# A change to a kernel

A Trainium2 kernel in Tile. Each change is traced through the code before it is run; then its result is given, and at the end why.

## The inputs

From the reference program:

~~~python
D_MODEL = 1024
BATCH = 1
SEQ = 256
DEPTH = 1
HEAD_DIM = 64
MOBA_HEADS = 8
DSA_HEADS = 8
N_HEADS = MOBA_HEADS + DSA_HEADS
MIX_WIDTH = N_HEADS * HEAD_DIM
MOBA_WIDTH = MOBA_HEADS * HEAD_DIM
DSA_WIDTH = DSA_HEADS * HEAD_DIM
MOBA_BLOCK = 256
MOBA_TOPK = 3
IDX_HEADS = 4
IDX_DIM = 64
DSA_TOPK_MAX = 256
N_BUCKETS = 32
MAX_DISTANCE = 4096
PEER_HEADS = 8
PEER_NKEYS = 128
PEER_EXPERTS = PEER_NKEYS * PEER_NKEYS
PEER_DKEY = 256
PEER_TOPK = 16
Q_CHUNK = 128
T_CHUNK = 128
EPS = 1e-6
PROJ_SIZES = (MOBA_WIDTH, MOBA_WIDTH, MOBA_WIDTH, DSA_WIDTH, DSA_WIDTH, DSA_WIDTH,
              IDX_HEADS * IDX_DIM, IDX_DIM, IDX_HEADS)
PROJ_WIDTH = 3 * MOBA_WIDTH + 3 * DSA_WIDTH + IDX_HEADS * IDX_DIM + IDX_DIM + IDX_HEADS
kernel_name = 'hybrid_moba_dsa_peer_adaln'
_drawn_inputs = setup_inputs
def setup_inputs(seed: int = 0) -> dict:
    key = jax.random.key(seed)
    ks = jax.random.split(key, 14)
    f32 = jnp.float32
    nrm = lambda k, shape, s: jax.random.normal(k, shape, f32) * s
    return {
        'x': nrm(ks[0], (BATCH, SEQ, D_MODEL), 1.0),
        'c': nrm(ks[1], (BATCH, D_MODEL), 1.0),
        'w_ada': nrm(ks[2], (DEPTH, D_MODEL, 6 * D_MODEL), 0.5 * D_MODEL ** -0.5),
        'b_ada': nrm(ks[3], (DEPTH, 6 * D_MODEL), 0.02),
        'norm_attn': 1.0 + nrm(ks[4], (DEPTH, D_MODEL), 0.02),
        'norm_ffn': 1.0 + nrm(ks[5], (DEPTH, D_MODEL), 0.02),
        'w_in': nrm(ks[6], (DEPTH, D_MODEL, PROJ_WIDTH), D_MODEL ** -0.5),
        'w_out': nrm(ks[7], (DEPTH, MIX_WIDTH, D_MODEL), MIX_WIDTH ** -0.5),
        'rel_bias': nrm(ks[8], (N_HEADS, N_BUCKETS), 0.5),
        'peer_wq': nrm(ks[9], (DEPTH, D_MODEL, PEER_HEADS * PEER_DKEY), D_MODEL ** -0.5),
        'peer_subkeys': nrm(ks[10], (DEPTH, PEER_HEADS, 2, PEER_NKEYS, PEER_DKEY // 2), (PEER_DKEY // 2) ** -0.5),
        'peer_u': nrm(ks[11], (DEPTH, PEER_EXPERTS, D_MODEL), D_MODEL ** -0.5),
        'peer_v': nrm(ks[12], (DEPTH, PEER_EXPERTS, D_MODEL), PEER_HEADS ** -0.5),
        'norm_final': 1.0 + nrm(ks[13], (D_MODEL,), 0.02),
    }
def setup_inputs(seed=0):
    import zlib
    import numpy as np
    out = dict(_drawn_inputs(seed))
    spreads = {}
    factors = {'b_ada': 3.368, 'norm_attn': 6.521, 'norm_ffn': 6.376, 'norm_final': 2.739}
    for name, (base, spread) in spreads.items():
        noise = np.random.default_rng([zlib.crc32(name.encode()), seed]).standard_normal(out[name].shape)
        drawn = base * np.exp(spread * noise) if base else spread * noise
        out[name] = __import__('jax').numpy.asarray(drawn.astype(out[name].dtype))
    for name, factor in factors.items():
        out[name] = (out[name] * factor).astype(out[name].dtype)
    return out
~~~

## The kernel

This version passes the check below.

~~~python
from contextlib import ExitStack
import concourse.bass as bass
import concourse.tile as tile
from concourse import mybir
from concourse._compat import with_exitstack
FT = mybir.dt.float32
FR = mybir.dt.float32r
HT = mybir.dt.float16
BF = mybir.dt.bfloat16
U32 = mybir.dt.uint32
AF = mybir.ActivationFunctionType
OP = mybir.AluOpType
AX = mybir.AxisListType
T = 256
D = 1024
NK = 128
EPS = 1e-6
NEG = -1.0e30
SENT = -3.0e38
GSCALE = 32768.0
BUCKET_START = [0, 1, 2, 3, 4, 5, 6, 7, 8, 9, 10, 11, 12, 13, 14, 15, 16, 23, 32, 46, 64, 91, 128, 182]
CAND_N = [16 // (a + 1) for a in range(16)]
CAND_OFF = [sum(CAND_N[:a]) for a in range(16)]
NCAND = sum(CAND_N)
W_AT = {(1, 0): 6, (1, 1): 4, (0, 0): 0, (0, 1): 0}
W0BUFS = 12
XL_DVE = [1, 0, 1, 0, 1, 0, 1, 0]
@with_exitstack
def hybrid_kernel(ctx, tc, io, out, dbg=None):
    nc = tc.nc
    dbg = dbg or {}
    PS = bass.MemoryType.PSUM
    def pool(name, bufs=1, stack=ctx, **kw):
        return stack.enter_context(tc.tile_pool(name=name, bufs=bufs, **kw))
    cst = pool("cst")
    st = pool("st")
    hx = pool("hx")
    psum = pool("psum", space=PS)
    def bank(tag, bufs=1):
        return psum.tile([128, 512], FT, tag=tag, name=tag, bufs=bufs)
    def bank_a():
        return bank("pa", 2)
    def bank_b():
        return bank("pb", 2)
    pf_stack = ctx.enter_context(ExitStack())
    pf = pool("pf", stack=pf_stack)
    EARLY = 4
    seq = [io["wqk"][3 + k] for k in range(EARLY)]
    seq += [io["wv"][0, k] for k in range(4)]
    seq += [io["wqk"][k] for k in range(3 + EARLY, 11)]
    seq += [io["wqk"][k] for k in range(3)]
    seq += [io["wv"][1, k] for k in range(4)]
    seq += [io["wqk"][k] for k in range(11, 19)]
    seq += [io["wo"][k] for k in range(8)]
    seq += [io["wq"][k] for k in range(16)]
    N_PRE = len(seq)
    seq += [io["U"][k] for k in range(NK)]
    N_U = len(seq)
    seq += [io["V"][:, k, :] for k in range(NK)]
    at = {"load": 0, "split": 0, "use": 0}
    raws, parts = {}, {}
    def raw_tile():
        return st.tile([128, 1024], FT, tag="raw", name="raw", bufs=4)
    def load_next():
        k = at["load"]
        raws[k] = raw_tile()
        nc.sync.dma_start(raws[k], seq[k])
        at["load"] += 1
    def lo_engine(k):
        if k >= N_U:
            return nc.vector
        if k >= N_PRE:
            return nc.vector if k - N_PRE >= 36 and k % 5 == 0 else nc.gpsimd
        return nc.vector if k % 8 == 7 else nc.gpsimd
    def split(raw, lo_eng, pl=None, bufs=3):
        pl = pl or st
        hi = pl.tile([128, 1024], FR, tag="hi", name="hi", bufs=bufs)
        nc.scalar.activation(hi, raw, AF.Copy)
        lo = pl.tile([128, 1024], FR, tag="lo", name="lo", bufs=bufs)
        lo_eng.tensor_tensor(lo, raw, hi[:].bitcast(FT), op=OP.subtract)
        return hi, lo
    def ahead(nload, nsplit):
        while at["load"] < min(at["use"] + nload, len(seq)):
            load_next()
        while at["split"] < min(at["use"] + nsplit, len(seq)):
            k = at["split"]
            parts[k] = split(raws.pop(k), lo_engine(k))
            at["split"] += 1
    def take():
        ahead(5, 3)
        at["use"] += 1
        return parts.pop(at["use"] - 1)
    def mm3(ps, lh, ll, rh, rl, first, last):
        nc.tensor.matmul(ps, lh, rh, start=first, stop=False)
        nc.tensor.matmul(ps, lh, rl, start=False, stop=False)
        nc.tensor.matmul(ps, ll, rh, start=False, stop=last)
    small = cst.tile([128, 72], FT, name="small")
    nc.sync.dma_start(small, io["small"])
    cT, bada = small[:, 0:8], small[:, 8:56]
    nat, nff = small[:, 56:64], small[:, 64:72]
    oh = pf.tile([32, 256], FT, name="oh")
    nc.sync.dma_start(oh, io["onehot"])
    rbT = pf.tile([32, 16], FT, name="rbT")
    nc.sync.dma_start(rbT, io["rbT"])
    start = ctx.enter_context(ExitStack())
    start.enter_context(tc.manual_schedule())
    w0_stack = ctx.enter_context(ExitStack())
    w0 = pool("w0", stack=w0_stack)
    xT = hx.tile([128, 8, T], FT, name="xT")
    def ada_load(part, c):
        w = pf.tile([128, 1024], FT, tag="wada", name="wada", bufs=2)
        nc.sync.dma_start(w, io["w_ada"][c * 128:(c + 1) * 128, part * 1024:(part + 1) * 1024])
        return w
    nc.sync.dma_start(xT[:, 0:4, :], io["xT"][:, 0:4, :])
    nc.sync.dma_start(xT[:, 4:8, :], io["xT"][:, 4:8, :])
    first_w = {}
    for part, half in ((1, 0), (1, 1), (0, 0), (0, 1)):
        for c in range(8):
            if c == W_AT[part, half]:
                load_next()
            w = first_w[part, half, c] = w0.tile([128, 512], FT, tag="wada", name="wada", bufs=W0BUFS)
            col = part * 1024 + half * 512
            nc.sync.dma_start(w, io["w_ada"][c * 128:(c + 1) * 128, col:col + 512])
    sc = cst.tile([128, 8], FT, name="sc")
    tc.keep_in_program_order(nc.scalar.preload_act_table_set("natural_log_exp_and_others"))
    nc.scalar.activation(sc, cT, AF.Exp, scale=-1.0)
    nc.vector.tensor_scalar(sc, sc, 1.0, None, op0=OP.add)
    nc.vector.reciprocal(sc, sc)
    nc.vector.tensor_tensor(sc, sc, cT, op=OP.mult)
    jp = pf.tile([128, 128], FT, name="jp")
    nc.gpsimd.iota(jp, pattern=[[1, 128]], base=0, channel_multiplier=-1,
                   allow_small_or_imprecise_dtypes=True)
    ident = cst.tile([128, 128], FT, name="ident")
    nc.vector.tensor_scalar(ident, jp, 0.0, None, op0=OP.is_equal)
    ones = cst.tile([128, 128], FT, name="ones")
    nc.vector.memset(ones, 1.0)
    epsc = cst.tile([128, 1], FT, name="epsc")
    nc.vector.memset(epsc, EPS)
    offs = cst.tile([128, 2, 16], BF, name="offs")
    for a in range(16):
        nc.gpsimd.memset(offs[:, 0, a:a + 1], float(CAND_OFF[a]))
        nc.gpsimd.memset(offs[:, 1, a:a + 1], float(CAND_OFF[a] - (CAND_OFF[a - 1] if a else 0)))
    iota = cst.tile([128, 128], HT, name="iota")
    nc.gpsimd.iota(iota, pattern=[[1, 128]], base=0, channel_multiplier=0, allow_small_or_imprecise_dtypes=True)
    iotab = cst.tile([128, 16], BF, name="iotab")
    nc.gpsimd.iota(iotab, pattern=[[1, 16]], base=0, channel_multiplier=0, allow_small_or_imprecise_dtypes=True)
    mod = cst.tile([128, 48], FT, name="mod")
    amul = cst.tile([128, 2, 8], FT, name="amul")
    def rsqrt_steps(ps, m, y, t, scale):
        nc.vector.tensor_scalar(m, ps, scale, EPS, op0=OP.mult, op1=OP.add)
        nc.scalar.activation(t, ps, AF.Ln, bias=epsc, scale=scale)
        nc.scalar.activation(y, t, AF.Exp, scale=-0.5)
        yield None
        nc.vector.scalar_tensor_tensor(t, m, -0.5, y, op0=OP.mult, op1=OP.mult)
        nc.vector.tensor_tensor(t, t, y, op=OP.mult)
        nc.vector.scalar_tensor_tensor(y, t, 1.5, y, op0=OP.add, op1=OP.mult)
        yield y
    def rows_rsqrt_steps(ps, n):
        r3 = [pf.tile([128, T], FT, tag="r3", name="r3", bufs=4) for _ in range(3)]
        return rsqrt_steps(ps[:, :T], *r3, 1.0 / n)
    def rows_rsqrt(ps, n):
        return list(rows_rsqrt_steps(ps, n))[1]
    def ada_step(acc, w, c):
        if c == 0:
            nc.vector.tensor_scalar(acc, w, sc[:, c:c + 1], None, op0=OP.mult)
        else:
            nc.vector.scalar_tensor_tensor(acc, w, sc[:, c:c + 1], acc, op0=OP.mult, op1=OP.add)
    def acc_tile():
        return pf.tile([128, 1024], FT, tag="acc", name="acc", bufs=2)
    def ada_sum(part):
        acc = acc_tile()
        for c in range(8):
            ada_step(acc, ada_load(part, c), c)
        return acc
    def ada_half(part, acc, half):
        p = bank("c1" if half else "c2")
        for q in range(4):
            nc.tensor.transpose(p[:, q * 128:(q + 1) * 128], acc[:, (half * 4 + q) * 128:(half * 4 + q + 1) * 128], ident)
        s = slice(part * 8 + half * 4, part * 8 + half * 4 + 4)
        nc.vector.tensor_reduce(mod[:, s], p.rearrange("p (q k) -> p q k", q=4), axis=AX.X, op=OP.add)
        nc.vector.tensor_tensor(mod[:, s], mod[:, s], bada[:, s], op=OP.add)
    def ada_cols(part, acc):
        for half in range(2):
            ada_half(part, acc, half)
    def square_sum(ms, x, c):
        sq = pf.tile([128, T], FT, tag="sq", name="sq", bufs=2)
        nc.scalar.activation(sq, x[:, c, :], AF.Square)
        nc.tensor.matmul(ms[:, :T], ones, sq, start=(c == 0), stop=(c == 7))
    def scaled(xa, rstd, which):
        for c in range(8):
            nc.vector.scalar_tensor_tensor(xa[:, c, :], xT[:, c, :], amul[:, which, c:c + 1], rstd, op0=OP.mult, op1=OP.mult)
            yield c
    def shifted(xa, c, part, hi, lo):
        sh = mod[:, part * 8 + c:part * 8 + c + 1]
        nc.scalar.activation(hi[:, c, :], xa[:, c, :], AF.Identity, bias=sh)
        nc.vector.scalar_tensor_tensor(lo[:, c, :], xa[:, c, :], sh, hi[:, c, :].bitcast(FT), op0=OP.add, op1=OP.subtract)
    def h_tiles():
        return (hx.tile([128, 8, T], FR, tag="hh", name="hh"), hx.tile([128, 8, T], FR, tag="hl", name="hl"))
    def busy(n):
        p = bank_b()
        for _ in range(n):
            nc.tensor.matmul(p[:, :128], ident, ones, start=True, stop=True)
    fps = bank("c2")
    nc.tensor.matmul(fps[:16, :256], rbT, oh, start=True, stop=True)
    fr = pf.tile([16, 384], FT, name="fr")
    nc.gpsimd.memset(fr, NEG)
    nc.scalar.activation(fr[:, :256], fps[:16, :256], AF.Copy)
    xa = pf.tile([128, 8, T], FT, tag="yl", name="xa")
    xh = pf.tile([128, 8, T], FR, tag="yh", name="xh")
    xl = w0.tile([128, 8, T], FR, name="xl")
    acc1, acc0 = acc_tile(), acc_tile()
    ms = bank("c0")
    shr = cst.tile([128, 8, 2], FR, name="shr")
    cols = cst.tile([128, EARLY], FT, name="cols")
    early_w = []
    hh, hl = h_tiles()
    def ada_first(part, half, c):
        ada_step((acc1 if part else acc0)[:, half * 512:half * 512 + 512], first_w[part, half, c], c)
    def early_split():
        k = len(early_w)
        early_w.append(split(raws.pop(k), lo_engine(k), w0, EARLY))
        at["split"] += 1
        at["use"] += 1
    def early_mm(k, half):
        hi, lo = early_w[k]
        for c in range(half * 4, half * 4 + 4):
            w = slice(c * 128, c * 128 + 128)
            mm3(early_ps[k][:, :T], hi[:, w], lo[:, w], xh[:, c, :], xl[:, c, :], c == 0, c == 7)
    def early_shift(k, half):
        hi, lo = early_w[k]
        for c in range(half * 4, half * 4 + 4):
            for j, wt in enumerate((hi, lo)):
                nc.tensor.matmul(early_ps[k][:, T:T + 2], wt[:, c * 128:c * 128 + 128], shr[:, c, :],
                                 start=(c == 0 and j == 0), stop=(c == 7 and j == 1))
    def xa_half(half):
        s = slice(half * 4, half * 4 + 4)
        m = slice(8 + half * 4, 12 + half * 4)
        nc.vector.scalar_tensor_tensor(amul[:, 0, s], mod[:, m], 1.0, nat[:, s], op0=OP.add, op1=OP.mult)
        for c in range(half * 4, half * 4 + 4):
            nc.vector.scalar_tensor_tensor(xa[:, c, :], xT[:, c, :], amul[:, 0, c:c + 1], rstd, op0=OP.mult, op1=OP.mult)
            nc.scalar.activation(xh[:, c, :], xa[:, c, :], AF.Copy)
            (nc.vector if XL_DVE[c] else nc.gpsimd).tensor_tensor(xl[:, c, :], xa[:, c, :], xh[:, c, :].bitcast(FT), op=OP.subtract)
    def sh_half(half):
        s = slice(half * 4, half * 4 + 4)
        nc.scalar.activation(shr[:, s, 0], mod[:, s], AF.Copy)
        nc.vector.tensor_tensor(shr[:, s, 1], mod[:, s], shr[:, s, 0].bitcast(FT), op=OP.subtract)
        for c in range(half * 4, half * 4 + 4):
            shifted(xa, c, 0, hh, hl)
    for c in range(8):
        square_sum(ms, xT, c)
    for c in range(4):
        ada_first(1, 0, c)
    rs = rows_rsqrt_steps(ms, D)
    next(rs)
    ada_first(1, 0, 4)
    rstd = next(rs)
    for c in range(5, 8):
        ada_first(1, 0, c)
    early_split()
    ada_half(1, acc1, 0)
    xa_half(0)
    for c in range(8):
        ada_first(1, 1, c)
    early_ps = [bank_b(), bank_b(), bank("c3"), bank("c0")]
    early_mm(0, 0)
    early_split()
    early_mm(1, 0)
    ada_half(1, acc1, 1)
    xa_half(1)
    early_mm(0, 1)
    early_mm(1, 1)
    for k in (2, 3):
        early_split()
        early_mm(k, 0)
        early_mm(k, 1)
    for c in range(8):
        ada_first(0, 0, c)
    ada_half(0, acc0, 0)
    sh_half(0)
    for k in range(EARLY):
        early_shift(k, 0)
    ahead(5, 2)
    for c in range(8):
        ada_first(0, 1, c)
    ada_half(0, acc0, 1)
    sh_half(1)
    for k in range(EARLY):
        early_shift(k, 1)
        nc.vector.tensor_reduce(cols[:, k:k + 1], early_ps[k][:, T:T + 2], axis=AX.X, op=OP.add)
    start.close()
    w0_stack.close()
    at_stack = ctx.enter_context(ExitStack())
    pa = pool("pa", stack=at_stack)
    dp = pool("dp", stack=at_stack, space=bass.MemoryType.DRAM)
    frd = dp.tile([16, 384], FT, name="frd")
    nc.sync.dma_start(frd, fr)
    bias = pa.tile([128, 16, T], FT, name="bias")
    fa = frd[:]
    for g in range(2):
        nc.sync.dma_start(bias[:, 8 * g:8 * g + 8, :],
                          bass.AP(tensor=fa.tensor, offset=fa.offset + 8 * g * 384, ap=[[1, 128], [384, 8], [1, T]]))
    def rev(ap):
        return ap.rearrange("p (g n) -> p g n", g=2)[:, :, ::-1]
    def evacuate(dst, ps, back, shift=None):
        src = rev(ps[:, :T]) if back else ps[:, :T].rearrange("p (g n) -> p g n", g=2)
        dst = dst.rearrange("p (g n) -> p g n", g=2)
        if shift is None:
            nc.scalar.activation(dst, src, AF.Copy)
        else:
            nc.scalar.activation(dst, src, AF.Identity, bias=shift)
    def proj(dst, back=False):
        hi, lo = take()
        ps = bank_a()
        for c in range(8):
            w = slice(c * 128, c * 128 + 128)
            mm3(ps[:, :T], hi[:, w], lo[:, w], hh[:, c, :], hl[:, c, :], c == 0, c == 7)
        evacuate(dst, ps, back)
    v = pa.tile([128, 2, 1024], FT, tag="v", name="v")
    yh = pf.tile([128, 8, T], FR, tag="yh", name="yh")
    yl = pf.tile([128, 8, T], FR, tag="yl", name="yl")
    smask = pa.tile([128, 384], FT, name="smask")
    SPANS = ((0, 256), (256, 128))
    def vproj(g):
        pv = [bank_a() for _ in range(2)]
        for k in range(4):
            hi, lo = take()
            for c2 in range(2):
                c = 2 * k + c2
                w = slice(c2 * 512, c2 * 512 + 512)
                for tt in range(2):
                    ts = slice(tt * 128, tt * 128 + 128)
                    mm3(pv[tt], hh[:, c, ts], hl[:, c, ts], hi[:, w], lo[:, w], c == 0, c == 7)
        for tt in range(2):
            nc.scalar.activation(v[:, tt, g * 512:(g + 1) * 512], pv[tt], AF.Copy)
    def queries(i):
        qT = pa.tile([128, T], FT, tag="qT", name="qT", bufs=3)
        kT = pa.tile([128, T], FT, tag="kT", name="kT", bufs=3)
        if 2 * i < EARLY:
            for k, dst in ((2 * i, qT), (2 * i + 1, kT)):
                evacuate(dst, early_ps[k], not k % 2, cols[:, k:k + 1])
        else:
            proj(qT, back=True)
            proj(kT)
        return qT, kT
    def softmax(i, qT, kT):
        out = []
        for hh2 in range(2):
            head = 2 * i + hh2
            r = slice(hh2 * 64, hh2 * 64 + 64)
            ps = bank_b()
            nc.tensor.matmul(ps[:, 0:256], qT[r, 128:256], kT[r, :], start=True, stop=True)
            nc.tensor.matmul(ps[:, 256:384], qT[r, 0:128], kT[r, 0:128], start=True, stop=True)
            s = pa.tile([128, 384], FT, tag="s", name="s", bufs=2)
            nc.vector.scalar_tensor_tensor(s[:, 0:256], ps[:, 0:256], 0.125, bias[:, head, :], op0=OP.mult, op1=OP.add)
            nc.vector.scalar_tensor_tensor(s[:, 256:384], ps[:, 256:384], 0.125, bias[:, head, 128:256],
                                           op0=OP.mult, op1=OP.add)
            if i >= 4:
                nc.vector.tensor_tensor(s, s, smask, op=OP.add)
            mx = pa.tile([128, 8], FT, tag="mx", name="mx", bufs=4)
            p = pa.tile([128, 384], FT, tag="p", name="p", bufs=5)
            for k, (a, n) in enumerate(SPANS):
                nc.vector.tensor_reduce(mx[:, k:k + 1], s[:, a:a + n], axis=AX.X, op=OP.max, negate=True)
                nc.scalar.activation(p[:, a:a + n], s[:, a:a + n], AF.Exp, bias=mx[:, k:k + 1], accum_out=mx[:, 2 + k:3 + k])
            nc.vector.reciprocal(mx[:, 4:6], mx[:, 2:4])
            for k, (a, n) in enumerate(SPANS):
                nc.vector.tensor_scalar(p[:, a:a + n], p[:, a:a + n], mx[:, 4 + k:5 + k], None, op0=OP.mult)
            out.append(p)
        return out
    def values(i, ps2):
        py = bank("c3")
        for hh2, p in enumerate(ps2):
            r = slice(hh2 * 64, hh2 * 64 + 64)
            pt = bank("c0" if hh2 == 0 else "c2")
            nc.tensor.transpose(pt[:, 0:128], p[:, 256:384], ident)
            nc.tensor.transpose(pt[:, 128:256], p[:, 0:128], ident)
            nc.tensor.transpose(pt[:, 256:384], p[:, 128:256], ident)
            pT = pa.tile([128, 384], FT, tag="pT", name="pT", bufs=2)
            nc.scalar.activation(pT, pt[:, :384], AF.Copy)
            hs = slice((2 * i + hh2) * 64, (2 * i + hh2) * 64 + 64)
            nc.tensor.matmul(py[r, 0:256], v[:, 0, hs], rev(pT[:, 0:256]), start=True, stop=False)
            nc.tensor.matmul(py[r, 128:256], v[:, 1, hs], pT[:, 383:255:-1], start=False, stop=True)
        nc.scalar.activation(yh[:, i, :], py[:, :T], AF.Copy)
        nc.vector.tensor_tensor(yl[:, i, :], py[:, :T], yh[:, i, :].bitcast(FT), op=OP.subtract)
    IX = {}
    def indexer():
        iq = [pa.tile([128, T], FT, name=f"iq{i}") for i in range(2)]
        for i in range(2):
            proj(iq[i], back=True)
        ik = pa.tile([128, T], FT, name="ik")
        proj(ik)
        IX.update(iq=iq, ik=ik)
    def indexer_norm():
        iq, ik = IX["iq"], IX["ik"]
        raw = pa.tile([128, 32], FT, name="iwraw")
        nc.sync.dma_start(raw, io["wiw"])
        wh = pa.tile([128, 32], FR, name="iwh")
        nc.scalar.activation(wh, raw, AF.Copy)
        wl = pa.tile([128, 32], FR, name="iwl")
        nc.vector.tensor_tensor(wl, raw, wh[:].bitcast(FT), op=OP.subtract)
        pw = bank_a()
        for c in range(8):
            w = slice(c * 4, c * 4 + 4)
            mm3(pw[:4, :T], wh[:, w], wl[:, w], hh[:, c, :], hl[:, c, :], c == 0, c == 7)
        iwT = pa.tile([4, T], FT, name="iwT")
        nc.scalar.activation(iwT.rearrange("p (g n) -> p g n", g=2), rev(pw[:4, :T]), AF.Copy, scale=0.5)
        IX["iwT"] = iwT
        sq = pf.tile([128, T], FT, tag="sq", name="sq", bufs=2)
        nc.scalar.activation(sq, ik, AF.Square)
        pm = bank("c1")
        nc.tensor.matmul(pm[:, :T], ones[:64, :], sq[:64, :], start=True, stop=True)
        nc.vector.tensor_tensor(ik, ik, rows_rsqrt(pm, 64), op=OP.mult)
    def indexer_top():
        iq, ik, iwT = IX["iq"], IX["ik"], IX["iwT"]
        pw2 = bank_a()
        for tt in range(2):
            nc.tensor.transpose(pw2[:, tt * 4:tt * 4 + 4], iwT[:, tt * 128:tt * 128 + 128], ident[:4, :4])
        iw = pa.tile([128, 8], FT, name="iw")
        nc.vector.tensor_copy(iw, pw2[:, :8])
        work = [pa.tile([128, 384], FT, name=f"wk{i}") for i in range(2)]
        nc.gpsimd.memset(work[0], 0.0)
        for (a, n), base in zip(SPANS, (255, 127)):
            nc.gpsimd.affine_select(work[0][:, a:a + n], work[0][:, a:a + n], pattern=[[-1, n]],
                                    compare_op=OP.is_ge, fill=SENT, base=base, channel_multiplier=-1)
        for h in range(4):
            ps = bank_b()
            r = slice((h % 2) * 64, (h % 2) * 64 + 64)
            nc.tensor.matmul(ps[:, 0:256], iq[h // 2][r, 128:256], ik[r, :], start=True, stop=True)
            nc.tensor.matmul(ps[:, 256:384], iq[h // 2][r, 0:128], ik[r, 0:128], start=True, stop=True)
            rel = pa.tile([128, 384], FT, tag="rel", name="rel", bufs=1)
            nc.scalar.activation(rel, ps[:, :384], AF.Relu)
            src, dst = work[h % 2], work[(h + 1) % 2]
            for (a, n), tt in zip(SPANS, (1, 0)):
                nc.vector.scalar_tensor_tensor(dst[:, a:a + n], rel[:, a:a + n], iw[:, tt * 4 + h:tt * 4 + h + 1],
                                               src[:, a:a + n], op0=OP.mult, op1=OP.add)
        cur = work[0]
        for rnd in range(8):
            m8 = pa.tile([128, 2, 8], FT, tag="m8", name="m8", bufs=2)
            nxt = work[(rnd + 1) % 2]
            for k, (a, n) in enumerate(SPANS):
                nc.vector.max(m8[:, k, :], cur[:, a:a + n])
                nc.vector.match_replace(nxt[:, a:a + n], m8[:, k, :], cur[:, a:a + n], SENT)
            cur = nxt
        nc.vector.tensor_scalar(smask, cur, SENT, NEG, op0=OP.not_equal, op1=OP.mult)
    QK, P = {}, {}
    def A(i):
        QK[i] = queries(i)
    def S(i):
        P[i] = softmax(i, *QK.pop(i))
    def B(i):
        values(i, P.pop(i))
    A(0); A(1)
    vproj(0)
    S(0)
    g1 = ada_sum(2)
    A(2); S(1); B(0); A(3); S(2); B(1)
    indexer()
    S(3); B(2)
    indexer_norm()
    ada_cols(2, g1)
    vproj(1)
    B(3)
    indexer_top()
    A(4); A(5); S(4)
    sc2 = ada_sum(4)
    A(6); S(5); B(4)
    A(7); S(6); B(5)
    ada_cols(4, sc2)
    S(7); B(6)
    nc.vector.scalar_tensor_tensor(amul[:, 1, :], mod[:, 32:40], 1.0, nff, op0=OP.add, op1=OP.mult)
    B(7)
    ms = bank("c0")
    for db in range(8):
        if db == 1:
            sh2 = ada_sum(3)
        if db == 6:
            ada_cols(3, sh2)
        hi, lo = take()
        ps = bank_a()
        for c in range(8):
            w = slice(c * 128, c * 128 + 128)
            mm3(ps[:, :T], hi[:, w], lo[:, w], yh[:, c, :], yl[:, c, :], c == 0, c == 7)
        nc.vector.scalar_tensor_tensor(xT[:, db, :], ps[:, :T], mod[:, 16 + db:17 + db], xT[:, db, :],
                                       op0=OP.mult, op1=OP.add)
        if db:
            square_sum(ms, xT, db - 1)
    square_sum(ms, xT, 7)
    subT = pa.tile([128, 16, NK], FT, tag="v", name="subT")
    nc.sync.dma_start(subT, io["subT"])
    xa = pf.tile([128, 8, T], FT, tag="yl", name="xa")
    hh, hl = h_tiles()
    for c in scaled(xa, rows_rsqrt(ms, D), 1):
        shifted(xa, c, 3, hh, hl)
    rt_stack = ctx.enter_context(ExitStack())
    rt = pool("rt", stack=rt_stack, side="right")
    def top16(x, vals, idx):
        nc.vector.max(vals[:, 0:8], x)
        nc.vector.max_index(idx[:, 0:8], vals[:, 0:8], x)
        nc.vector.match_replace(x, vals[:, 0:8], x, SENT)
        nc.vector.max(vals[:, 8:16], x)
        nc.vector.max_index(idx[:, 8:16], vals[:, 8:16], x)
    sv = rt.tile([128, 2, 16, 16], FT, name="sv")
    si = rt.tile([128, 2, 16, 16], U32, name="si")
    def scores(hp, qT):
        ps = bank_b()
        for tt in range(2):
            nc.tensor.matmul(ps[:, tt * 128:(tt + 1) * 128], qT[:, tt * 128:tt * 128 + 128], subT[:, hp, :],
                             start=True, stop=True)
        s = rt.tile([128, 2, NK], FT, tag="sk", name="sk", bufs=4)
        nc.scalar.activation(s.rearrange("p a n -> p (a n)"), ps[:, :T], AF.Copy)
        for tt in range(2):
            top16(s[:, tt, :], sv[:, tt, hp, :], si[:, tt, hp, :])
    def pq_tile():
        return pa.tile([128, T], FT, tag="qT", name="pq", bufs=3)
    ahead(5, 2)
    two = [take(), take()]
    pss = [bank_a(), bank_a()]
    for c in range(8):
        w = slice(c * 128, c * 128 + 128)
        for (hi, lo), ps in zip(two, pss):
            mm3(ps[:, :T], hi[:, w], lo[:, w], hh[:, c, :], hl[:, c, :], c == 0, c == 7)
    pq = []
    for ps in pss:
        pq.append(pq_tile())
        nc.scalar.activation(pq[-1], ps[:, :T], AF.Copy)
    for hp in range(16):
        if hp < 14:
            pq.append(pq_tile())
            proj(pq[-1])
        scores(hp, pq.pop(0))
    at_stack.close()
    pf_stack.close()
    i1T = cst.tile([128, T], FT, name="i1T")
    i2T = cst.tile([128, T], FT, name="i2T")
    ghT = cst.tile([128, T], FT, name="ghT")
    glT = cst.tile([128, T], FT, name="glT")
    sides = []
    def route(tt):
        cand = rt.tile([128, 8, NCAND], FT, tag="cand", name="cand")
        sif = rt.tile([128, 16, 16], FT, tag="sif", name="sif")
        cv = rt.tile([128, 8, 16], FT, tag="cv", name="cv")
        cp = rt.tile([128, 8, 16], U32, tag="cp", name="cp")
        svh = sv[:, tt].rearrange("p (h q) k -> p h q k", q=2)
        def cands():
            for a in range(8):
                n = CAND_N[a]
                nc.vector.tensor_tensor(cand[:, :, CAND_OFF[a]:CAND_OFF[a] + n], svh[:, :, 1, 0:n],
                                        svh[:, :, 0, a:a + 1].to_broadcast([128, 8, n]), op=OP.add)
            nc.vector.tensor_tensor(cand[:, :, CAND_OFF[8]:NCAND], svh[:, :, 0, 8:16],
                                    svh[:, :, 1, 0:1].to_broadcast([128, 8, 8]), op=OP.add)
            nc.vector.tensor_copy(sif, si[:, tt])
        sides.append((cands, 2.2))
        for h in range(8):
            sides.append((lambda h=h: top16(cand[:, h, :], cv[:, h, :], cp[:, h, :]), 0.8))
        def gates():
            e = rt.tile([128, 8, 16], FT, tag="e", name="e")
            z = rt.tile([128, 8], FT, tag="z", name="z")
            nc.vector.tensor_tensor(e, cv, cv[:, :, 0:1].to_broadcast([128, 8, 16]), op=OP.subtract)
            nc.scalar.activation(e, e, AF.Exp)
            nc.vector.tensor_reduce(z, e, axis=AX.X, op=OP.add)
            nc.vector.reciprocal(z, z)
            nc.vector.scalar_tensor_tensor(e, e, GSCALE, z[:, :, None].to_broadcast([128, 8, 16]), op0=OP.mult, op1=OP.mult)
            st8["e"] = e
        sides.append((gates, 1.0))
        st8 = {}
        def gatesT():
            p = bank("c0")
            nc.tensor.transpose(p[:, :128], st8["e"].rearrange("p h k -> p (h k)"), ident)
            ts = slice(tt * 128, tt * 128 + 128)
            g16 = rt.tile([128, 128], HT, tag="g16", name="g16")
            nc.vector.tensor_copy(g16, p[:, :128])
            nc.vector.tensor_copy(ghT[:, ts], g16)
            nc.vector.tensor_tensor(glT[:, ts], p[:, :128], ghT[:, ts], op=OP.subtract)
        def big(name):
            return rt.tile([128, 8, 16, 16], BF, tag="big", name=name, bufs=2)
        def bk(x):
            return x[:, :, :, None].to_broadcast([128, 8, 16, 16])
        def ba(x):
            return x[:, :, None, :].to_broadcast([128, 8, 16, 16])
        def dec0():
            sih = sif.rearrange("p (h q) k -> p h q k", q=2)
            c = rt.tile([128, 8, 16], BF, tag="cb", name="cb")
            nc.vector.tensor_copy(c, cp)
            d0 = rt.tile([128, 8, 16], BF, tag="d0", name="d0")
            nc.vector.tensor_copy(d0[:, :, 0:1], sih[:, :, 0, 0:1])
            nc.vector.tensor_tensor(d0[:, :, 1:16], sih[:, :, 0, 1:16], sih[:, :, 0, 0:15], op=OP.subtract)
            x1 = rt.tile([128, 8, 16], BF, tag="x1", name="x1")
            nc.vector.tensor_copy(x1, sih[:, :, 1, :])
            st8.update(c=c, d0=d0, x1=x1)
        def dec1():
            st8["ge"] = ge = big("ge")
            nc.vector.tensor_tensor(ge, bk(st8["c"]), offs[:, 0, None, None, :].to_broadcast([128, 8, 16, 16]), op=OP.is_ge)
        def red(name, m):
            r = rt.tile([128, 8, 16], FT, tag=name, name=name)
            nc.vector.tensor_reduce(r, m, axis=AX.X, op=OP.add)
            return r
        def dec2():
            m = big("m")
            nc.vector.tensor_tensor(m, st8["ge"], ba(st8["d0"]), op=OP.mult)
            st8["i1"] = red("i1", m)
        def dec3():
            m = big("m")
            nc.vector.tensor_tensor(m, st8["ge"], offs[:, 1, None, None, :].to_broadcast([128, 8, 16, 16]), op=OP.mult)
            o = red("o", m)
            b = rt.tile([128, 8, 16], BF, tag="b", name="b")
            nc.vector.tensor_tensor(b, st8["c"], o, op=OP.subtract)
            st8["b"] = b
        def dec4():
            eq = big("eq")
            nc.vector.tensor_tensor(eq, bk(st8["b"]), iotab[:, None, None, :16].to_broadcast([128, 8, 16, 16]), op=OP.is_equal)
            m = big("m")
            nc.vector.tensor_tensor(m, eq, ba(st8["x1"]), op=OP.mult)
            st8["i2"] = red("i2", m)
        def dec5():
            ts = slice(tt * 128, tt * 128 + 128)
            for nm, dst in (("i1", i1T), ("i2", i2T)):
                p = bank("c0")
                nc.tensor.transpose(p[:, :128], st8[nm].rearrange("p h k -> p (h k)"), ident)
                nc.vector.tensor_copy(dst[:, ts], p[:, :128])
        sides.extend([(dec0, 0.6), (dec1, 2.5), (gatesT, 0.6), (dec2, 4.0), (dec3, 4.2), (dec4, 6.5), (None, 3.0), (dec5, 0.5)])
    route(0)
    route(1)
    SPL = 96
    sa_pool = pool("sa")
    storeA = sa_pool.tile([128, SPL, T], FT, name="storeA")
    sb_pool = None
    ph_stack = ctx.enter_context(ExitStack())
    ph = pool("phu", stack=ph_stack)
    J0 = 36
    gdone = 0
    spend = 0.0
    def pieces(j0, j1):
        if j0 < SPL:
            yield storeA, j0, j0, min(j1, SPL)
        if j1 > SPL:
            yield storeB, max(j0, SPL) - SPL, max(j0, SPL), j1
    done = 0
    def weights(g, j):
        t0 = 4 * g
        o = ph.tile([128, 3, 4, 128], HT, tag="oh", name="oh", bufs=2)
        w = bank_b()
        for q in range(4):
            t = t0 + q
            nc.vector.tensor_scalar(o[:, 0, q, :], iota, i1T[:, t:t + 1], None, op0=OP.is_equal)
            nc.vector.tensor_scalar(o[:, 1, q, :], iota, i2T[:, t:t + 1], ghT[:, t:t + 1], op0=OP.is_equal, op1=OP.mult)
            nc.vector.tensor_scalar(o[:, 2, q, :], iota, i2T[:, t:t + 1], glT[:, t:t + 1], op0=OP.is_equal, op1=OP.mult)
            qs = slice(q * 128, q * 128 + 128)
            nc.tensor.matmul(w[:, qs], o[:, 0, q, :], o[:, 1, q, :], start=True, stop=False)
            nc.tensor.matmul(w[:, qs], o[:, 0, q, :], o[:, 2, q, :], start=False, stop=True)
        wv = w.rearrange("p (q i) -> p i q", q=4)
        for s, a, lo_, hi_ in pieces(0, j):
            dst = s[:, a:a + hi_ - lo_, t0:t0 + 4]
            nc.vector.scalar_tensor_tensor(dst, wv[:, lo_:hi_, :], 1.0 / GSCALE, dst, op0=OP.mult, op1=OP.mult)
        for s, a, lo_, hi_ in pieces(j, 128):
            nc.scalar.activation(s[:, a:a + hi_ - lo_, t0:t0 + 4], wv[:, lo_:hi_, :], AF.Copy, scale=1.0 / GSCALE)
    def row(j):
        return storeA[:, j, :] if j < SPL else storeB[:, j - SPL, :]
    for j in range(128):
        spend += 2.4
        while sides and sides[0][1] <= spend:
            f, cost = sides.pop(0)
            spend -= cost
            if f:
                f()
        if j == J0:
            assert not sides
            rt_stack.close()
            sb_pool = pool("sb", side="right")
            storeB = sb_pool.tile([128, 128 - SPL, T], FT, name="storeB")
        while gdone < 64 and gdone < (j - J0 + 1) * 64 / (120 - J0):
            weights(gdone, j)
            gdone += 1
            done = 4 * gdone
        hi, lo = take()
        ps = bank_a()
        for c in range(8):
            w = slice(c * 128, c * 128 + 128)
            mm3(ps[:, :T], hi[:, w], lo[:, w], hh[:, c, :], hl[:, c, :], c == 0, c == 7)
        r = row(j)
        if done < T:
            nc.scalar.activation(r[:, done:], ps[:, done:T], AF.Gelu)
        if done:
            gt = ph.tile([128, T], FT, tag="gt", name="gt", bufs=2)
            nc.scalar.activation(gt[:, :done], ps[:, :done], AF.Gelu)
            nc.vector.tensor_tensor(r[:, :done], gt[:, :done], r[:, :done], op=OP.mult)
    ph_stack.close()
    ph = pool("phv", reuse_waits="tile")
    tc.keep_in_program_order(nc.scalar.preload_act_table_set("natural_log_exp_and_others"))
    acc = [bank(f"c{i}") for i in range(4)]
    x2 = hx.tile([128, 2, D], FT, tag="hh", name="x2")
    rows = hx.tile([128, 2, D], FT, tag="hl", name="rows")
    tail = []
    for j in range(128):
        r = row(j)
        wh = ph.tile([128, T], FR, tag="wh", name="wh", bufs=3)
        wl = ph.tile([128, T], FR, tag="wl", name="wl", bufs=3)
        nc.scalar.activation(wh, r, AF.Copy)
        nc.vector.tensor_tensor(wl, r, wh[:].bitcast(FT), op=OP.subtract)
        hi, lo = take()
        def vmm(tt, half, j=j, wh=wh, wl=wl, hi=hi, lo=lo):
            ts = slice(tt * 128, tt * 128 + 128)
            w = slice(half * 512, half * 512 + 512)
            mm3(acc[tt * 2 + half], wh[:, ts], wl[:, ts], hi[:, w], lo[:, w], j == 0, j == 127)
        if j < 125:
            for k in range(4):
                vmm(k // 2, k % 2)
        else:
            tail.append(vmm)
        if j in (5, 7):
            for tt in (j // 2 - 2,):
                for half in range(2):
                    p = bank_a()
                    for q in range(4):
                        nc.tensor.transpose(p[:, q * 128:(q + 1) * 128], xT[:, half * 4 + q, tt * 128:tt * 128 + 128], ident)
                    nc.scalar.activation(x2[:, tt, half * 512:half * 512 + 512], p, AF.Copy)
        if 4 <= j < 12:
            c = j - 4
            w = raw_tile()
            nc.sync.dma_start(w, io["w_ada"][c * 128:(c + 1) * 128, 5 * 1024:6 * 1024])
            if c == 0:
                nc.vector.tensor_scalar(rows[:, 0, :], w, sc[:, 0:1], None, op0=OP.mult)
            else:
                nc.vector.scalar_tensor_tensor(rows[:, 0, :], w, sc[:, c:c + 1], rows[:, 0, :], op0=OP.mult, op1=OP.add)
        if j == 12:
            b5 = raw_tile()[0:1, :]
            nc.sync.dma_start(b5, io["b_ada"][:, 5 * 1024:6 * 1024])
            nc.vector.tensor_tensor(rows[0:1, 0, :], rows[0:1, 0, :], b5, op=OP.add)
            for half in range(2):
                p = bank_a()
                nc.tensor.matmul(p, ones, rows[:, 0, half * 512:half * 512 + 512], start=True, stop=True)
                nc.scalar.activation(rows[:, 1, half * 512:half * 512 + 512], p, AF.Copy)
            nf = io["norm_final"]
            nc.sync.dma_start(rows[:, 0, :], bass.AP(tensor=nf.tensor, offset=nf.offset, ap=[[0, 128], [1, D]]))
    for k in range(4):
        for vmm in tail:
            vmm(k // 2, k % 2)
    for tt in range(2):
        o = raw_tile()
        sq2 = raw_tile()
        on = st.tile([128, 1024], FT, tag="hi", name="on", bufs=3)
        q = ph.tile([128, 8], FT, tag="q", name="q", bufs=2)
        for half in range(2):
            w = slice(half * 512, half * 512 + 512)
            nc.vector.tensor_tensor(o[:, w], acc[tt * 2 + half], rows[:, 1, w], op=OP.mult)
            nc.vector.tensor_tensor(o[:, w], o[:, w], x2[:, tt, w], op=OP.add)
            nc.scalar.activation(sq2[:, w], o[:, w], AF.Square, accum_out=q[:, half:half + 1])
            (nc.vector if half else nc.gpsimd).tensor_tensor(on[:, w], o[:, w], rows[:, 0, w], op=OP.mult)
        nc.vector.tensor_tensor(q[:, 2:3], q[:, 0:1], q[:, 1:2], op=OP.add)
        rs = list(rsqrt_steps(q[:, 2:3], q[:, 3:4], q[:, 4:5], q[:, 5:6], 1.0 / D))[1]
        for half in range(2):
            w = slice(half * 512, half * 512 + 512)
            if half:
                nc.vector.tensor_scalar(on[:, w], on[:, w], rs, None, op0=OP.mult)
                nc.sync.dma_start(out[tt * 128:tt * 128 + 128, w], on[:, w])
            else:
                nc.scalar.activation(on[:, w], on[:, w], AF.Copy, scale=rs)
                nc.scalar.dma_start(out[tt * 128:tt * 128 + 128, w], on[:, w])
def kernel(**inputs):
    import numpy as np
    import concourse.bacc as bacc
    from concourse.bass_utils import run_bass_kernel_spmd
    arrays = layout(inputs)
    nc = bacc.Bacc("TRN2", target_bir_lowering=False, num_devices=1)
    io = {n: nc.dram_tensor(n, a.shape, mybir.dt.from_np(a.dtype), kind="ExternalInput").ap() for n, a in arrays.items()}
    out = nc.dram_tensor("out_0_dram", (T, D), FT, kind="ExternalOutput").ap()
    with tile.TileContext(nc) as tc:
        hybrid_kernel(tc, io, out)
    r = run_bass_kernel_spmd(nc, [arrays], core_ids=[0])
    return np.asarray(r.results[0]["out_0_dram"]).reshape(1, T, D)
def layout(inputs):
    import numpy as np
    a = {n: np.asarray(v) for n, v in inputs.items()}
    def cols(w, idx):
        return w[:, idx].reshape(8, 128, -1).transpose(1, 0, 2).reshape(128, -1)
    w_in = a["w_in"][0]
    r = np.arange
    qk = [3072 + r(128), 3200 + r(128), np.concatenate([3328 + r(64)] * 2)]
    for base in (0, 1536):
        for i in range(4):
            qk += [base + 128 * i + r(128), base + 512 + 128 * i + r(128)]
    wv = [[cols(w_in[:, b:b + 512], r(512)).reshape(128, 4, 1024)[:, k] for k in range(4)] for b in (1024, 2560)]
    col = lambda v: v.reshape(-1, 128).T
    onehot = np.zeros((32, 256), np.float32)
    for m in range(256):
        onehot[max(b for b, d in enumerate(BUCKET_START) if d <= 255 - m), m] = 1.0
    res = {
        "xT": a["x"][0].T.reshape(8, 128, T).transpose(1, 0, 2),
        "small": np.concatenate([col(a["c"][0]), col(a["b_ada"][0]), col(a["norm_attn"][0]), col(a["norm_ffn"][0])], 1),
        "w_ada": a["w_ada"][0],
        "b_ada": a["b_ada"],
        "norm_final": a["norm_final"],
        "onehot": onehot,
        "rbT": a["rel_bias"].T,
        "wqk": np.stack([cols(w_in, i) for i in qk]),
        "wiw": cols(w_in, 3392 + r(4)),
        "wv": np.stack([np.stack(x) for x in wv]),
        "wo": np.stack([cols(a["w_out"][0], 128 * i + r(128)) for i in range(8)]),
        "wq": np.stack([cols(a["peer_wq"][0], 128 * i + r(128)) for i in range(16)]),
        "subT": a["peer_subkeys"][0].reshape(16, NK, 128).transpose(2, 0, 1),
        "U": a["peer_u"][0].reshape(NK, NK, 8, 128).transpose(1, 3, 2, 0).reshape(NK, 128, 1024),
        "V": a["peer_v"][0].reshape(NK, NK, D),
    }
    return {n: np.ascontiguousarray(v) for n, v in res.items()}
~~~

## The check

Each version is built for the chip and then run in the instruction-level simulator with its race detector on. The run must end, and the outputs must be finite and agree with the reference within bounds. A version can fail by a data race, a semaphore race, a deadlock, NaN or inf, wrong values, a read of memory that it has not written, or a refusal by the build. The simulator fills memory that was never written with NaN and refuses most reads of bytes that still belong to an earlier tile. Tile gives a tile its slot at its first write; tiles of one tag take their slots in the order in which the code first writes them, while other ready work may be reordered; a deadlock over slots is found when the kernel is built.

## Change 1, to the kernel above

~~~diff
--- before.py
+++ after.py
@@ -22,9 +22,13 @@
 CAND_N = [16 // (a + 1) for a in range(16)]
 CAND_OFF = [sum(CAND_N[:a]) for a in range(16)]
 NCAND = sum(CAND_N)
-W_AT = {(1, 0): 6, (1, 1): 4, (0, 0): 0, (0, 1): 0}
-W0BUFS = 12
-XL_DVE = [1, 0, 1, 0, 1, 0, 1, 0]
+W_AT = [(1, 0, 6), (1, 1, 0), (1, 1, 4), (0, 0, 0), (0, 0, 4)]
+W0BUFS = 16
+BUSY0 = 13
+BUSY1 = 10
+BUSY2 = 8
+XL_DVE = [1, 1, 1, 1, 1, 0, 1, 0]
+ADA_PE = {(1, 0): (0, 2, 4), (1, 1): (0, 1, 2, 3), (0, 0): (0, 1), (0, 1): (0, 1)}
 @with_exitstack
 def hybrid_kernel(ctx, tc, io, out, dbg=None):
     nc = tc.nc
@@ -116,11 +120,13 @@
     first_w = {}
     for part, half in ((1, 0), (1, 1), (0, 0), (0, 1)):
         for c in range(8):
-            if c == W_AT[part, half]:
+            if (part, half, c) in W_AT:
                 load_next()
             w = first_w[part, half, c] = w0.tile([128, 512], FT, tag="wada", name="wada", bufs=W0BUFS)
             col = part * 1024 + half * 512
             nc.sync.dma_start(w, io["w_ada"][c * 128:(c + 1) * 128, col:col + 512])
+    ones = cst.tile([128, 128], FT, name="ones")
+    nc.vector.memset(ones, 1.0)
     sc = cst.tile([128, 8], FT, name="sc")
     tc.keep_in_program_order(nc.scalar.preload_act_table_set("natural_log_exp_and_others"))
     nc.scalar.activation(sc, cT, AF.Exp, scale=-1.0)
@@ -132,8 +138,6 @@
                    allow_small_or_imprecise_dtypes=True)
     ident = cst.tile([128, 128], FT, name="ident")
     nc.vector.tensor_scalar(ident, jp, 0.0, None, op0=OP.is_equal)
-    ones = cst.tile([128, 128], FT, name="ones")
-    nc.vector.memset(ones, 1.0)
     epsc = cst.tile([128, 1], FT, name="epsc")
     nc.vector.memset(epsc, EPS)
     offs = cst.tile([128, 2, 16], BF, name="offs")
@@ -160,8 +164,8 @@
         return rsqrt_steps(ps[:, :T], *r3, 1.0 / n)
     def rows_rsqrt(ps, n):
         return list(rows_rsqrt_steps(ps, n))[1]
-    def ada_step(acc, w, c):
-        if c == 0:
+    def ada_step(acc, w, c, first):
+        if first:
             nc.vector.tensor_scalar(acc, w, sc[:, c:c + 1], None, op0=OP.mult)
         else:
             nc.vector.scalar_tensor_tensor(acc, w, sc[:, c:c + 1], acc, op0=OP.mult, op1=OP.add)
@@ -170,7 +174,7 @@
     def ada_sum(part):
         acc = acc_tile()
         for c in range(8):
-            ada_step(acc, ada_load(part, c), c)
+            ada_step(acc, ada_load(part, c), c, c == 0)
         return acc
     def ada_half(part, acc, half):
         p = bank("c1" if half else "c2")
@@ -183,7 +187,7 @@
         for half in range(2):
             ada_half(part, acc, half)
     def square_sum(ms, x, c):
-        sq = pf.tile([128, T], FT, tag="sq", name="sq", bufs=2)
+        sq = pf.tile([128, T], FT, tag="sq", name="sq", bufs=4)
         nc.scalar.activation(sq, x[:, c, :], AF.Square)
         nc.tensor.matmul(ms[:, :T], ones, sq, start=(c == 0), stop=(c == 7))
     def scaled(xa, rstd, which):
@@ -196,26 +200,56 @@
         nc.vector.scalar_tensor_tensor(lo[:, c, :], xa[:, c, :], sh, hi[:, c, :].bitcast(FT), op0=OP.add, op1=OP.subtract)
     def h_tiles():
         return (hx.tile([128, 8, T], FR, tag="hh", name="hh"), hx.tile([128, 8, T], FR, tag="hl", name="hl"))
-    def busy(n):
-        p = bank_b()
+    def busy(n, p=None):
+        p = p or bank_b()
         for _ in range(n):
-            nc.tensor.matmul(p[:, :128], ident, ones, start=True, stop=True)
-    fps = bank("c2")
-    nc.tensor.matmul(fps[:16, :256], rbT, oh, start=True, stop=True)
-    fr = pf.tile([16, 384], FT, name="fr")
-    nc.gpsimd.memset(fr, NEG)
-    nc.scalar.activation(fr[:, :256], fps[:16, :256], AF.Copy)
+            nc.tensor.matmul(p[:, :128], ones, ones, start=True, stop=True)
     xa = pf.tile([128, 8, T], FT, tag="yl", name="xa")
     xh = pf.tile([128, 8, T], FR, tag="yh", name="xh")
     xl = w0.tile([128, 8, T], FR, name="xl")
-    acc1, acc0 = acc_tile(), acc_tile()
+    acc0, acc1 = acc_tile(), acc_tile()
     ms = bank("c0")
     shr = cst.tile([128, 8, 2], FR, name="shr")
     cols = cst.tile([128, EARLY], FT, name="cols")
     early_w = []
     hh, hl = h_tiles()
-    def ada_first(part, half, c):
-        ada_step((acc1 if part else acc0)[:, half * 512:half * 512 + 512], first_w[part, half, c], c)
+    v = None
+    def vproj_steps(g):
+        pv = [bank_a() for _ in range(2)]
+        for k in range(4):
+            hi, lo = take()
+            for c2 in range(2):
+                c = 2 * k + c2
+                w = slice(c2 * 512, c2 * 512 + 512)
+                for tt in range(2):
+                    ts = slice(tt * 128, tt * 128 + 128)
+                    mm3(pv[tt], hh[:, c, ts], hl[:, c, ts], hi[:, w], lo[:, w], c == 0, c == 7)
+            yield None
+        for tt in range(2):
+            nc.scalar.activation(v[:, tt, g * 512:(g + 1) * 512], pv[tt], AF.Copy)
+    def ada_dve(part, half, *chunks):
+        for c in chunks:
+            ada_step((acc1 if part else acc0)[:, half * 512:half * 512 + 512], first_w[part, half, c], c,
+                     c == next(i for i in range(8) if i not in ADA_PE[part, half]))
+    def ada_pe(part, half):
+        p = bank("c3" if half else "c2")
+        chunks = ADA_PE[part, half]
+        row = pf.tile([1, 512], FT, tag="row", name="row", bufs=2)
+        for c in chunks:
+            nc.tensor.matmul(p[0:1, :], sc[:, c:c + 1], first_w[part, half, c], start=(c == chunks[0]), stop=(c == chunks[-1]))
+            yield None
+        nc.scalar.activation(row, p[0:1, :], AF.Copy)
+        yield None
+        for q in range(4):
+            w = slice(q * 128, q * 128 + 128)
+            nc.tensor.matmul(p[:, q:q + 1], row[:, w], ones[0:1, 0:1], start=(q == 0), stop=False, skip_group_check=True)
+        yield None
+        for q in range(4):
+            nc.tensor.matmul(p[:, q:q + 1], (acc1 if part else acc0)[:, (half * 4 + q) * 128:(half * 4 + q + 1) * 128],
+                             ones[:, 0:1], start=False, stop=(q == 3), skip_group_check=True)
+        s = slice(part * 8 + half * 4, part * 8 + half * 4 + 4)
+        nc.vector.tensor_tensor(mod[:, s], p[:, 0:4], bada[:, s], op=OP.add)
+        yield None
     def early_split():
         k = len(early_w)
         early_w.append(split(raws.pop(k), lo_engine(k), w0, EARLY))
@@ -236,53 +270,78 @@
         s = slice(half * 4, half * 4 + 4)
         m = slice(8 + half * 4, 12 + half * 4)
         nc.vector.scalar_tensor_tensor(amul[:, 0, s], mod[:, m], 1.0, nat[:, s], op0=OP.add, op1=OP.mult)
+        def low(c):
+            (nc.vector if XL_DVE[c] else nc.gpsimd).tensor_tensor(xl[:, c, :], xa[:, c, :], xh[:, c, :].bitcast(FT), op=OP.subtract)
         for c in range(half * 4, half * 4 + 4):
             nc.vector.scalar_tensor_tensor(xa[:, c, :], xT[:, c, :], amul[:, 0, c:c + 1], rstd, op0=OP.mult, op1=OP.mult)
             nc.scalar.activation(xh[:, c, :], xa[:, c, :], AF.Copy)
-            (nc.vector if XL_DVE[c] else nc.gpsimd).tensor_tensor(xl[:, c, :], xa[:, c, :], xh[:, c, :].bitcast(FT), op=OP.subtract)
+            if c % 4:
+                low(c - 1)
+        low(c)
     def sh_half(half):
         s = slice(half * 4, half * 4 + 4)
         nc.scalar.activation(shr[:, s, 0], mod[:, s], AF.Copy)
         nc.vector.tensor_tensor(shr[:, s, 1], mod[:, s], shr[:, s, 0].bitcast(FT), op=OP.subtract)
         for c in range(half * 4, half * 4 + 4):
             shifted(xa, c, 0, hh, hl)
-    for c in range(8):
+    a10, a11, a00, a01 = ada_pe(1, 0), ada_pe(1, 1), ada_pe(0, 0), ada_pe(0, 1)
+    busy(BUSY0)
+    for c in range(4):
         square_sum(ms, xT, c)
-    for c in range(4):
-        ada_first(1, 0, c)
+    next(a10)
+    for c in range(4, 8):
+        square_sum(ms, xT, c)
+    ada_dve(1, 0, 1, 3)
     rs = rows_rsqrt_steps(ms, D)
     next(rs)
-    ada_first(1, 0, 4)
+    ada_dve(1, 0, 5)
+    next(a10); next(a10); next(a10)
+    fps = bank("c1")
+    nc.tensor.matmul(fps[:16, :256], rbT, oh, start=True, stop=True)
+    fr = pf.tile([16, 384], FT, name="fr")
+    nc.gpsimd.memset(fr, NEG)
+    nc.scalar.activation(fr[:, :256], fps[:16, :256], AF.Copy)
     rstd = next(rs)
-    for c in range(5, 8):
-        ada_first(1, 0, c)
+    ada_dve(1, 0, 6, 7)
+    next(a10)
+    busy(BUSY1)
     early_split()
-    ada_half(1, acc1, 0)
+    next(a10)
+    next(a11)
     xa_half(0)
-    for c in range(8):
-        ada_first(1, 1, c)
-    early_ps = [bank_b(), bank_b(), bank("c3"), bank("c0")]
+    early_ps = [bank_b(), bank_b(), bank("c0"), bank("c1")]
     early_mm(0, 0)
     early_split()
+    next(a11); next(a11)
     early_mm(1, 0)
-    ada_half(1, acc1, 1)
+    next(a11); next(a11); next(a11)
+    busy(BUSY2, early_ps[3])
+    ada_dve(1, 1, 4, 5, 6, 7)
+    next(a11)
     xa_half(1)
     early_mm(0, 1)
     early_mm(1, 1)
-    for k in (2, 3):
-        early_split()
-        early_mm(k, 0)
-        early_mm(k, 1)
-    for c in range(8):
-        ada_first(0, 0, c)
-    ada_half(0, acc0, 0)
+    next(a00); next(a00)
+    early_split()
+    early_mm(2, 0)
+    early_mm(2, 1)
+    next(a00); next(a00)
+    ada_dve(0, 0, *range(2, 8))
+    early_split()
+    early_mm(3, 0)
+    early_mm(3, 1)
+    next(a00)
     sh_half(0)
     for k in range(EARLY):
         early_shift(k, 0)
-    ahead(5, 2)
-    for c in range(8):
-        ada_first(0, 1, c)
-    ada_half(0, acc0, 1)
+    next(a01); next(a01)
+    ahead(6, 2)
+    vg = vproj_steps(0)
+    next(vg)
+    next(a01); next(a01)
+    ada_dve(0, 1, *range(2, 8))
+    next(vg)
+    next(a01)
     sh_half(1)
     for k in range(EARLY):
         early_shift(k, 1)
@@ -321,17 +380,8 @@
     smask = pa.tile([128, 384], FT, name="smask")
     SPANS = ((0, 256), (256, 128))
     def vproj(g):
-        pv = [bank_a() for _ in range(2)]
-        for k in range(4):
-            hi, lo = take()
-            for c2 in range(2):
-                c = 2 * k + c2
-                w = slice(c2 * 512, c2 * 512 + 512)
-                for tt in range(2):
-                    ts = slice(tt * 128, tt * 128 + 128)
-                    mm3(pv[tt], hh[:, c, ts], hl[:, c, ts], hi[:, w], lo[:, w], c == 0, c == 7)
-        for tt in range(2):
-            nc.scalar.activation(v[:, tt, g * 512:(g + 1) * 512], pv[tt], AF.Copy)
+        for _ in vproj_steps(g):
+            pass
     def queries(i):
         qT = pa.tile([128, T], FT, tag="qT", name="qT", bufs=3)
         kT = pa.tile([128, T], FT, tag="kT", name="kT", bufs=3)
@@ -404,7 +454,7 @@
         iwT = pa.tile([4, T], FT, name="iwT")
         nc.scalar.activation(iwT.rearrange("p (g n) -> p g n", g=2), rev(pw[:4, :T]), AF.Copy, scale=0.5)
         IX["iwT"] = iwT
-        sq = pf.tile([128, T], FT, tag="sq", name="sq", bufs=2)
+        sq = pf.tile([128, T], FT, tag="sq", name="sq", bufs=4)
         nc.scalar.activation(sq, ik, AF.Square)
         pm = bank("c1")
         nc.tensor.matmul(pm[:, :T], ones[:64, :], sq[:64, :], start=True, stop=True)
@@ -449,7 +499,8 @@
     def B(i):
         values(i, P.pop(i))
     A(0); A(1)
-    vproj(0)
+    for _ in vg:
+        pass
     S(0)
     g1 = ada_sum(2)
     A(2); S(1); B(0); A(3); S(2); B(1)
~~~

### Trace

1. The hunks, in order.
- `W_AT` becomes a list of five points, so `load_next` runs five times in the preamble; `W0BUFS` 12 to 16; busy counts; `XL_DVE`; `ADA_PE`.
- `ones` memset moved up.
- `ada_step` takes `first`; `ada_sum` passes `c == 0`.
- Tag "sq" bufs 2 to 4, at both sites.
- `busy` uses `ones, ones` and an optional bank; the `fps` block moves to bank c1.
- `acc0, acc1` order of tile() calls swapped, tag "acc", bufs=2.
- New `vproj_steps`, `ada_dve`, `ada_pe` (banks c2, c3; tag "row").
- `low(c)` delayed by one chunk.
- The start sequence is rewritten; `early_ps` is pb, pb, c0, c1; `ahead(6, 2)`; two steps of `vg` move inside the manual schedule.
- `vproj` drains the generator; `vproj(0)` is replaced by draining `vg`.

2. Space in `w0`. Before: 12×2 KiB + xl 8 KiB + hi/lo 2×4×4 KiB = 64 KiB. After: 72 KiB. `pf` grows by 2 KiB ("sq") and 4 KiB ("row"). Other pools: st 40 KiB, hx 24 KiB, pf about 39 KiB, cst a few KiB. The start total is about 180 KiB of 208. In the attention phase `pa` holds bias 16, v 8, smask 1.5, qT/kT 6, s 3, p 7.5, pT 3, iq/ik 3, iwT 1, wk 3, rel 1.5, about 54 KiB; with rt about 23 KiB the total stays below 200 KiB. Both fit. PSUM tags stay pa 2, pb 2, c0 to c3: eight banks.

3. Generator counts. `ada_pe` yields len(chunks)+3 times. a10: 6 yields, called 1+3+1+1 = 6. a11: 7, called 1+2+3+1 = 7. a00: 5, called 2+2+1 = 5. a01: 5, called 2+2+1 = 5. Each final step, which reads `acc`, follows the last `ada_dve` of that half: (1,0) covers 1,3,5,6,7; (1,1) 4..7; (0,x) 2..7. `first` picks chunks 1, 4, 2, 2, each the first one issued. All eight chunks are summed once.

4. Accumulation in `ada_pe`. The row sum sits on partition 0, copied to `row`. The matmul with `row[:, w]` (K=1, M=128) writes column q; `start=(q == 0)` clears the bank's bits on all four quadrants, so q=1..3 overwrite, and the `acc` matmuls then add. The Trainium skill ("PSUM — Partial Sum Buffer") gives this idiom. No other start lands on c2 or c3 between. Column q, partition m equals half-column q·128+m, matching `bada`.

5. Banks. c2: a10 then a00; c3: a11 then a01; each earlier tile ends with its `mod` add before the next first write. c1: `fps` is copied to `fr`, then `busy(BUSY2, early_ps[3])` writes columns 0..127, overwritten by `early_mm(3, 0)` with start. c0: `ms` is released after the `Ln`. pb: BUSY0, BUSY1, then early_ps[0], [1]; busy tiles have no reader. One question is `p = p or bank_b()`, which takes a tile's truth value; the tile class is not printed.

6. Raw slots, bufs=4. Sync queue order: raw0 before (1,0,6), raw1 before (1,1,0), raw2 before (1,1,4), raw3 before (0,0,0), raw4 before (0,0,4). raw4 needs raw0 freed by the first `early_split`, which needs only earlier loads. That edge closes. wada tile 16, (0,0,0), needs one of the first 16 wada tiles freed; tile 24..31 need (1,1,x), consumed by a11 and `ada_dve(1, 1, ...)`, which depend only on earlier loads. No cycle there.

7. `ahead(6, 2)`. At that point use=4, split=4, load=5. It loads indices 5..9 and splits 4 and 5. raw5, raw6, raw7 take slots of raw1..3; raw8 needs raw4 freed, raw9 needs raw5 freed. In program order the loads of raw8 and raw9 precede split 4 and 5, but they sit on the sync queue and the splits on ACT and GpSimd. The old code loaded only to index 8 against split 4, the same shape. Splits 4, 5 write st "hi"/"lo" slots 0, 1, free. Dependency edges on separate queues: no cycle.

8. First `next(vg)`: `take` with use=4 splits 6 (third slot) and matmuls read `hh[:, 0:2]`, written by `sh_half(0)`. Second `next(vg)`: use=5, `ahead(5, 3)` load bound 10, already met; split 7 needs hi slot 0, freed by the k=0 matmuls. These read `hh[:, 2:4]`, also written. `lo_engine(7)` is `nc.vector`: its subtract waits for hi7 on ACT, which waits for PE k=0. PE k=0 waits on `shifted` c=0,1, earlier on ACT and DVE. ACT order: split 6, row copy of a01 (needs PE a01 chunks, earlier), split 7. PE a01 row matmuls follow k=0. All backward edges.

9. Steps k=2, 3 run after `A(0); A(1)`, reading `hh[:, 4:8]` from `sh_half(1)`. The weight order in `seq` is unchanged: A(0), A(1) use `early_ps` and take nothing. The closure variable `v` is rebound in the enclosing function before the final copies, so it is the pa tile. The group in `pv` stays open over `early_shift`, which writes other banks.

10. `early_shift` with start on columns 256..257 clears bits of the bank after `early_mm(k, 1)` has finished, data kept; every `early_mm` precedes it on PE. `early_shift(k, 1)` continues with bits set from half 0. A(1) evacuates early_ps[2], [3] from c0, c1 before `values` and `ada_half` need them.

11. Operand legality. `sc[:, c:c + 1]` as fp32 stationary with M=1, N=512: one bank. `sc` is written before the first next. N=1 fp32 matmuls with K=1 from `row` at partition 0 and `ones[0:1, 0:1]`: plain fp32, not float32r; the passing code has M=4 and small transposes, but N=1 is new, and the Trainium skill does not say it is refused. The read `p[:, 0:4]` covers written columns only; `row` reads partition 0, all 512 columns written.

12. "acc" order: `acc1` is written first although `acc0` was called first. With bufs=2 both get slots at first write. The later `ada_sum` tile waits for a release, both arriving by the start's end. The swap is harmless. `low(c)` reads `xh[:, c]` after its ACT copy, tracked by Tile; c%4==0 skips, `low(c)` ends each half, so all eight are written.

13. Weighing. No step reached a failure. The riskiest new accesses are the shared-bank groups in `ada_pe`, closed by `start=(q == 0)`, and the raw9 load ahead of its freeing split, closed because split 5 depends on nothing behind it. Residual risk is a build refusal on slot order under the manual schedule, or a failure on `skip_group_check`. The forecast is a pass.

Verdict before the run: it passes the check (chance of passing: 66 in 100).

### Result

The version passed the check.

## Why change 1 passed

A near version deadlocked:

~~~text
DeadlockException: Deadlock detected!
Tile pb_364 (needed by I-365, InstMatmult from kernel.py::206) is waiting for a slot of tag 'pb' (without tag= or offset=, a tile's tag is its name) of pool 'psum' (bufs=2); all of that tag's slots are held by pb_324, pb_325.
Tile raw_543 (needed by I-544, InstDMACopy from kernel.py::71) is waiting for a slot of tag 'raw' (without tag= or offset=, a tile's tag is its name) of pool 'st' (bufs=4); all of that tag's slots are held by raw_112, raw_122, raw_132, raw_541.
[cut]
~~~

From that version to this one:

~~~diff
--- before.py
+++ after.py
@@ -201,6 +201,6 @@
     def h_tiles():
         return (hx.tile([128, 8, T], FR, tag="hh", name="hh"), hx.tile([128, 8, T], FR, tag="hl", name="hl"))
-    def busy(n):
-        p = bank_b()
+    def busy(n, p=None):
+        p = p or bank_b()
         for _ in range(n):
             nc.tensor.matmul(p[:, :128], ones, ones, start=True, stop=True)
@@ -316,5 +316,5 @@
     early_mm(1, 0)
     next(a11); next(a11); next(a11)
-    busy(BUSY2)
+    busy(BUSY2, early_ps[3])
     ada_dve(1, 1, 4, 5, 6, 7)
     next(a11)
~~~

The tightest place is the slot count of tag "pb", which `bank_b()` fixes at two through `bank("pb", 2)`. `early_ps = [bank_b(), bank_b(), bank("c0"), bank("c1")]` takes both slots. `early_mm(0, 0)` and `early_mm(1, 0)` write them first, and they stay held through `early_mm(0, 1)`, `early_shift` and the evacuation in `A(0)`.

The near version called `busy(BUSY2)` between those points, asking for a third "pb" tile. Its message shows this: pb_364, needed by the matmul I-365, waits while pb_324 and pb_325 hold both slots. Line 206 of that version is the matmul in `busy`, so pb_364 is the busy tile, and the two consecutively numbered holders are `early_ps[0]` and `early_ps[1]`. The holders' remaining matmuls stand behind the busy matmul in TensorE's program order inside `tc.manual_schedule()`, so no slot frees. The waiting raw_543 is likely a consequence, since its slots free only through work behind that stall. The build found the cycle, so no program existed.

The rule comes from the message and the code: a tag has only `bufs` slots, each held until its tile's last access.

`busy(BUSY2, early_ps[3])` with `p = p or bank_b()` allocates nothing new. It writes `p[:, :128]` of the c1 tile once `fps` is copied out, and `early_mm(3, 0)` later overwrites those columns with start set. `busy(BUSY0)` and `busy(BUSY1)` precede `early_ps` and have no reader, so their slots free in time.

On a chip. No chip run of this version is shown, and a pass in the simulator leaves that open.

The trace in hindsight. Step 5 decided it: it placed the third busy run on c1 and listed the "pb" users, without asking what a third live "pb" tile would do. Step 13 did not rank that place as riskiest.

False: step 2, "pf about 39 KiB". It leaves out the two 4 KiB "wada" slots that `ada_load` takes from `pf`; the tags of `pf` sum to about 47 KiB. The conclusion that the pools fit still holds.

Step 2's pool totals were estimates. The pass settles, for build and simulator only, the truth value in `p or bank_b()`, the N=1 matmuls, `skip_group_check` and the slot order under the manual schedule.

To carry over. When a change adds filler matmuls or any new PSUM tile inside a manually scheduled stretch, count the live tiles of that tag against `bufs` at the point of its first write. Check whether the current holders' last accesses stand behind it on the same engine or depend on work that does.
